# A change to a kernel

A Trainium2 kernel in Tile. Each change is traced through the code before it is run; then its result is given, and at the end why.

## The inputs

From the reference program:

~~~python
D_MODEL = 1024
BATCH = 1
SEQ = 1024
DEPTH = 1
D_MIX = 2 * D_MODEL
SSD_WIDTH = D_MIX // 2
SSD_HEAD_DIM = 64
SSD_HEADS = SSD_WIDTH // SSD_HEAD_DIM
SSD_GROUPS = 2
SSD_HPG = SSD_HEADS // SSD_GROUPS
SSD_STATE = 128
CONV_WIDTH = 4
RET_WIDTH = D_MIX - SSD_WIDTH
RET_HEADS = 8
RET_V_DIM = RET_WIDTH // RET_HEADS
RET_QK_DIM = RET_V_DIM // 2
CHUNK = 128
D_FF = -(-8 * D_MODEL // (3 * 256)) * 256
ROPE_BASE = 10000.0
EPS = 1e-6
DT_MIN = 0.001
DT_MAX = 0.1
BC_WIDTH = SSD_GROUPS * SSD_STATE
CONV_CH = SSD_WIDTH + 2 * BC_WIDTH
QK_WIDTH = RET_HEADS * RET_QK_DIM
PROJ_SIZES = [SSD_WIDTH, CONV_CH, SSD_HEADS, QK_WIDTH, QK_WIDTH, RET_WIDTH, RET_WIDTH]
PROJ_SPLITS = [int(s) for s in np.cumsum(PROJ_SIZES)[:-1]]
D_PROJ = sum(PROJ_SIZES)
kernel_name = "hybrid_ssd_retention_parallel_heads"
_first_inputs = setup_inputs
_narrow_inputs = setup_inputs
~~~

The reference program's inputs, by name, type and shape:

~~~text
x: float32 [1, 1024, 1024]
norm1_w: float32 [1, 1024]
w_in: float32 [1, 1024, 5648]
conv_w: float32 [1, 4, 1536]
conv_b: float32 [1, 1536]
dt_bias: float32 [1, 16]
a_log: float32 [1, 16]
d_skip: float32 [1, 16]
ssd_norm_w: float32 [1, 1024]
ret_norm_w: float32 [1, 1024]
w_out: float32 [1, 2048, 1024]
norm2_w: float32 [1, 1024]
w_gate: float32 [1, 1024, 2816]
w_up: float32 [1, 1024, 2816]
w_down: float32 [1, 2816, 1024]
final_norm_w: float32 [1024]
~~~

## The kernel

This version passes the check below. Parts that the changes do not touch are left out, as marked.

~~~python
from contextlib import ExitStack
import numpy as np
import concourse.bass as bass
import concourse.tile as tile
from concourse import mybir
from concourse._compat import with_exitstack
F32 = mybir.dt.float32
F32R = mybir.dt.float32r
I32 = mybir.dt.int32
AF = mybir.ActivationFunctionType
ALU = mybir.AluOpType
PSUM = bass.MemoryType.PSUM
DRAM = bass.MemoryType.DRAM
P = 128
DM = 1024
SEQ = 1024
TH = 512
NT = TH // P
DFF = 2816
NF = DFF // P
SH, SP_, SG = 16, 64, 2
RH, RD = 8, 64
EPS = 1e-6
C_Z, C_X, C_DT, C_Q, C_K, C_V, C_G = 0, 1024, 2560, 2576, 3088, 3600, 4624
NXB = 12
_o = np.cumsum([0, 128, 128, 128, RH * 128, 8 * 32, 8 * 32, RH, RH, 4])
K_ID, K_TRI, K_SUF, K_RM, K_COS, K_SIN, K_QD, K_KD, K_GC, K_N = [int(v) for v in _o]
# ... lines 28 to 49 left out
_CONST = _constants()
@with_exitstack
def block_kernel(ctx: ExitStack, tc: tile.TileContext, x, norm1_w, w_in, conv_w, conv_b,
# ... lines 53 to 55 left out
    x, w_in, conv_w, w_out = x[0], w_in[0], conv_w[0], w_out[0]
    w_gate, w_up, w_down, out = w_gate[0], w_up[0], w_down[0], out[0]
    sb = ctx.enter_context(tc.tile_pool(name="sb", bufs=1))
    psum = ctx.enter_context(tc.tile_pool(name="psum", bufs=1, space=PSUM))
    dram = ctx.enter_context(tc.tile_pool(name="dram", bufs=1, space=DRAM))
    uid = [0]
    def T(shape, tag, dt=F32, bufs=1):
        uid[0] += 1
        return sb.tile(list(shape), dt, tag=tag, name=f"{tag}_{uid[0]}", bufs=bufs)
    def bank(tag):
        uid[0] += 1
        return psum.tile([P, 512], F32, tag=tag, name=f"{tag}_{uid[0]}", bufs={"L": 5, "M": 3}[tag])
    def dt_(shape, tag, dt=F32):
        return dram.tile(list(shape), dt, tag=tag, name=tag)
    tt, stt, ts = nc.vector.tensor_tensor, nc.vector.scalar_tensor_tensor, nc.vector.tensor_scalar
    act = nc.scalar.activation
    kc = T([P, K_N], "kc")
    rows1 = T([8, P], "rows1")
    rows = T([84, P], "rows")
    nc.scalar.dma_start(kc[:, :K_RM], consts[:, :K_RM])
    nc.scalar.dma_start(rows1, norm1_w[0].rearrange("(k p) -> k p", p=P))
    for r0, n, src in ((0, 8, norm2_w[0].rearrange("(k p) -> k p", p=P)),
                       (8, 48, conv_w.rearrange("j (k p) -> (j k) p", p=P)),
                       (56, 12, conv_b[0].rearrange("(k p) -> k p", p=P)),
                       (68, 8, ret_norm_w[0].rearrange("(k p) -> k p", p=P)),
                       (76, 8, ssd_norm_w[0].rearrange("(k p) -> k p", p=P))):
        nc.gpsimd.dma_start(rows[r0:r0 + n, :], src)
    ident = kc[:, K_ID:K_ID + P]
    tri = kc[:, K_TRI:K_TRI + P]
    hb = T([P, 3 * SH], "hb")
    ones = T([P, P], "ones")
    nc.gpsimd.memset(ones, 1.0)
    def use_small():
        act(hb[:, SH:2 * SH], hb[:, SH:2 * SH], AF.Exp)
        ts(hb[:, SH:2 * SH], hb[:, SH:2 * SH], -1.0, None, op0=ALU.mult)
    def load_small():
        nc.sync.dma_start(kc[:, K_RM:], consts[:, K_RM:])
        for j, src in enumerate((dt_bias, a_log, d_skip)):
            nc.gpsimd.dma_start(hb[:, j * SH:(j + 1) * SH], src[0].partition_broadcast(P))
    dtb = hb[:, 0:SH]
    aneg = hb[:, SH:2 * SH]
    dsk = hb[:, 2 * SH:3 * SH]
    cols = T([P, 92], "cols")
    def make_cols(first):
        b = bank("M")
        src, n, o = (rows1, 8, 0) if first else (rows, 84, 8)
        tc.keep_in_program_order(nc.tensor.transpose(b[:, :n], src, ident[:n, :n]))
        for lo, hi, f in ((0, 8, 1.0),) if first else ((0, 8, 1.0), (8, 76, 0.5), (76, 84, 1.0)):
            act(cols[:, o + lo:o + hi], b[:, lo:hi], AF.Copy, scale=f)
    halo = T([P, NXB, 3], "halo")
    nc.gpsimd.memset(halo, 0.0)
    S = T([P, SG, 512], "S")
    RS = T([P, 4, P], "RS")
    zD = [[dt_([P, DM], f"zD{h}{c}") for c in range(NT)] for h in range(2)]
    vD = [[dt_([P, DM], f"vD{h}{c}") for c in range(NT)] for h in range(2)]
    gD = [[dt_([P, DM], f"gD{h}{c}") for c in range(NT)] for h in range(2)]
    mixD = [[dt_([8, P, TH], f"mixD{h}{s}") for s in range(2)] for h in range(2)]
    rD = [dt_([NT * SH, P], f"rD{h}") for h in range(2)]
    x2D = [[dt_([P, DM], f"x2D{h}{c}") for c in range(NT)] for h in range(2)]
    PRIO = 400
    HT = [f"h{k}" for k in range(8)]
    WS = [f"m{k}" for k in range(6, 14)]
    def mm(o, a, b, start=True, stop=True):
        tc.keep_in_program_order(nc.tensor.matmul(o, a, b, start=start, stop=stop))
    def tr(o, a):
        tc.keep_in_program_order(nc.tensor.transpose(o, a, ident))
    def copy(o, a):
        act(o, a, AF.Copy)
    def rsqrt(dst, src, scale, eps, n):
        w = T([P, 3, 16], "nw", bufs=3)
        v, t, i = w[:, 0, :n], w[:, 1, :n], w[:, 2, :n]
        ts(v, src, scale, eps, op0=ALU.mult, op1=ALU.add)
        ts(i.bitcast(I32), v.bitcast(I32), 1, None, op0=ALU.logical_shift_right)
        ts(dst.bitcast(I32), i.bitcast(I32), -1.0, 1597463007.0, op0=ALU.mult, op1=ALU.add)
        ts(v, v, -0.5, None, op0=ALU.mult)
        for _ in range(3):
            tt(t, dst, v, op=ALU.mult)
            tt(t, t, dst, op=ALU.mult)
            stt(dst, t, 1.5, dst, op0=ALU.add, op1=ALU.mult)
    def split(pair, src):
        act(pair[:, 0], src, AF.Copy)
        tt(pair[:, 1], src, pair[:, 0].bitcast(F32), op=ALU.subtract)
    def sumsq(dst, src):
        act(T([P, 512], "u", bufs=2), src, AF.Square, accum_out=dst)
    steps = []
    newest = {}
    hooks = {}
    def at(i, f):
        hooks.setdefault(i, []).append(f)
    def spread(fs, a, b):
        lo, hi = fs[0][0], fs[-1][0]
        for c, f in fs:
            at(a + int((b - a) * (c - lo) / (hi - lo)), f)
    class Block:
        def __init__(self, cm, lhs, srcs, begin, extra=None, pool="L", hold=None):
            self.cm, self.lhs, self.srcs, self.begin, self.extra = cm, lhs, srcs, begin, extra
            self.n = sum(n for _, _, n in srcs)
            self.K = srcs[0][0].shape[0] // P
            self.pool, self.hold = pool, hold
            self.first = len(steps)
            self.raw, self.pair = {}, {}
            steps.extend((self, k) for k in range(self.K))
            self.last = len(steps) - 1
        def load(self, k):
            raw = T([P, 512], "wr", bufs=5)
            o = 0
            for w, c0, n in self.srcs:
                nc.sync.dma_start(raw[:, o:o + n], w[k * P:(k + 1) * P, c0:c0 + n])
                o += n
            self.raw[k] = raw
        def divide(self, k):
            raw, n = self.raw.pop(k), self.n
            if self.hold and k >= self.K - 8:
                pair = T([P, 2, 512], self.hold[k - self.K + 8], F32R)
            else:
                pair = T([P, 2, 512], "wp", F32R, bufs=3)
            newest["act"] = act(pair[:, 0, :n], raw[:, :n], AF.Copy).ins
            newest["dve"] = tt(pair[:, 1, :n], raw[:, :n], pair[:, 0, :n].bitcast(F32),
                               op=ALU.subtract).ins
            self.pair[k] = pair
            if self.extra is not None:
                self.extra(k)
        def three(self, ps, j, k, wp):
            n, a = self.n, self.lhs()[k]
            s = slice(j * P, (j + 1) * P)
            st, sp = k == 0, k == self.K - 1
            if self.cm:
                mm(ps, wp[:, 0, s], a[:, 0, :], st, False)
                mm(ps, wp[:, 0, s], a[:, 1, :], False, False)
                mm(ps, wp[:, 1, s], a[:, 0, :], False, sp)
            else:
                mm(ps[:, :n], a[:, 0, s], wp[:, 0, :n], st, False)
                mm(ps[:, :n], a[:, 0, s], wp[:, 1, :n], False, False)
                mm(ps[:, :n], a[:, 1, s], wp[:, 0, :n], False, sp)
        def run(self, k):
            if k == 0:
                self.evac = self.begin(self)
                self.ps = [bank(self.pool) if self.pool else next(any_bank) for _ in range(4)]
            k0 = self.K - 8
            if self.hold and k >= k0:
                j, q = divmod(k - k0, 2)
                for kk in range(k0 + 4 * q, k0 + 4 * q + 4):
                    self.three(self.ps[j], j, kk, self.pair[kk])
                if q:
                    with tc.high_priority(PRIO):
# ... lines 201 to 208 left out
    def banks():
        while True:
            for t in "LLLLLMMM":
                yield bank(t)
    any_bank = banks()
    def ahead(i):
        n = i + 3
        for b, k in steps[i:i + 9]:
            if b.hold:
                g = b.last - 7
                if g - 3 <= i <= b.last:
                    n = max(n, min(b.last + 1, g + 2 * (i - g + 3)))
        return min(n, len(steps))
# ... lines 222 to 238 left out
    def norm_pieces(get, wcol, tags, res):
        st = {}
        def scale():
            xt, ssq = get()
            rs = T([P, NT], "rs", bufs=2)
# ... lines 244 to 248 left out
        def one(k):
            def f():
                b = bank("M")
                for t in range(NT):
                    tr(b[:, t * P:(t + 1) * P], st["x"][t][:, k * P:(k + 1) * P])
                hp = T([P, 2, TH], tags[k], F32R)
                w = cols[:, wcol + k:wcol + k + 1]
                act(hp[:, 0, :], b, AF.Copy, scale=w)
                stt(hp[:, 1, :], b, w, hp[:, 0, :].bitcast(F32), op0=ALU.mult, op1=ALU.subtract)
                res.append(hp)
            return f
        return scale, [one(k) for k in range(8)]
    def load_x(h):
        xt = []
        ssq = T([P, NT, 2], "ssq2", bufs=2)
        for t in range(NT):
            a = T([P, DM], f"x{t}")
            nc.sync.dma_start(a, x[h * TH + t * P:h * TH + (t + 1) * P, :])
            for b in range(2):
                sumsq(ssq[:, t, b:b + 1], a[:, b * 512:(b + 1) * 512])
            xt.append(a)
        return xt, ssq
    H = [{"hT": []}, {"hT": []}]
    def xbc_block(h, b):
        d = H[h]
        def conv(c, u, dst):
            def f():
                w = [cols[:, 16 + q * NXB + c:16 + q * NXB + c + 1] for q in range(4)]
                act(dst, u[:, 3:], AF.Identity, scale=w[3], bias=cols[:, 64 + c:65 + c])
                for q in range(3):
                    stt(dst, u[:, q:q + TH], w[q], dst, op0=ALU.mult, op1=ALU.add)
                t = T([P, TH], "u", bufs=2)
                act(t, dst, AF.Tanh)
                stt(dst, t, 1.0, dst, op0=ALU.add, op1=ALU.mult)
            return f
        def begin(blk):
            d.setdefault("xbc", [])
            d["xbc"] += [T([P, 2, TH], f"m{2 * b}"), T([P, 2, TH], f"m{2 * b + 1}")]
            us = {}
            def evac(j, ps):
                c = 4 * b + j
                if j % 2 == 0:
                    us[j // 2] = T([P, 2, TH + 3], f"m{14 + j // 2}")
                u = us[j // 2][:, j % 2, :]
                nc.gpsimd.tensor_copy(u[:, :3], halo[:, c, :])
                copy(u[:, 3:], ps[j])
                if h == 0:
                    nc.gpsimd.tensor_copy(halo[:, c, :], u[:, TH:])
                at(blk.last + 1 + 2 * j, conv(c, u, d["xbc"][c // 2][:, c % 2, :]))
            return evac
        return Block(True, lambda: d["hT"], [(w_in, C_X + 512 * b, 512)], begin)
    def spill_block(h, c0, b, dst, hold=None):
        def begin(blk):
            st = {}
            def evac(t, ps):
                if t % 2 == 0:
                    st[t // 2] = T([P, 2, 512], f"x{6 + t // 2}")
                s = st[t // 2][:, t % 2, :]
                copy(s, ps[t])
                nc.sync.dma_start(dst[t][:, b * 512:(b + 1) * 512], s)
            return evac
        return Block(False, lambda: H[h]["hT"], [(w_in, c0 + 512 * b, 512)], begin, hold=hold)
    def qk_block(h, b):
        d = H[h]
        c0, n = ((C_DT, 272), (C_Q + 256, 384), (C_K + 128, 384))[b]
        q0, nq, k0, nk = ((0, 4, 0, 0), (4, 4, 0, 2), (0, 0, 2, 6))[b]
        nh = nq + nk
        np_, p0 = nh // 2, (0, 2, 5)[b]
        def v(a):
            return a.rearrange("p (h j d) -> p h j d", j=2, d=32)
        def begin(blk):
            if b == 0:
                d["qk"] = T([P, 8, TH], "qk")
                d["ktok"] = T([P, NT, RH * RD], "ktok")
                d["dtr"] = T([P, NT, SH], "dtr", bufs=2)
            ev, rr = {}, {}
            def rope(t):
                def f():
                    g = h * NT + t
                    ab = T([P, 2, 512], f"m{14 + t % 2}")
                    A, B = ab[:, 0, :nh * RD], ab[:, 1, :nh * RD]
                    r = rr[t] = ev[t // 2][:, t % 2, :]
                    def bc(k):
                        return kc[:, k + 32 * g:k + 32 * g + 32].unsqueeze(1).unsqueeze(1) \
                            .to_broadcast([P, nh, 2, 32])
                    en = v(r[:, :nh * RD])
                    tt(v(A), en, bc(K_COS), op=ALU.mult)
                    tt(v(B), en, bc(K_SIN), op=ALU.mult)
                    ro = v(r[:, :nh * RD])
                    tt(ro[:, :, 0, :], v(A)[:, :, 0, :], v(B)[:, :, 1, :], op=ALU.subtract)
                    tt(ro[:, :, 1, :], v(B)[:, :, 0, :], v(A)[:, :, 1, :], op=ALU.add)
                    if nk:
                        nc.gpsimd.tensor_tensor(
                            d["ktok"][:, t, k0 * RD:(k0 + nk) * RD].rearrange(
                                "p (h d) -> p h d", d=RD),
                            r[:, nq * RD:nh * RD].rearrange("p (h d) -> p h d", d=RD),
                            kc[:, K_KD + k0:K_KD + k0 + nk].unsqueeze(2).to_broadcast([P, nk, RD]),
                            op=ALU.mult)
                return f
            def turn(t):
                def f():
                    m = bank("M")
                    for j in range(np_):
                        tr(m[:, j * P:(j + 1) * P], rr[t][:, j * P:(j + 1) * P])
                    act(d["qk"][:, p0:p0 + np_, t * P:(t + 1) * P],
                        m[:, :np_ * P].rearrange("p (j q) -> p j q", q=P), AF.Copy)
                return f
            def evac(t, pss):
                ps = pss[t]
                o = 16 if b == 0 else 0
                if b == 0:
                    tt(d["dtr"][:, t, :], ps[:, :SH], dtb, op=ALU.add)
                if t % 2 == 0:
                    ev[t // 2] = T([P, 2, 512], f"x{6 + t // 2}")
                e = ev[t // 2][:, t % 2, :]
                if nq:
                    tt(e[:, :nq * RD].rearrange("p (h d) -> p h d", d=RD),
                       ps[:, o:o + nq * RD].rearrange("p (h d) -> p h d", d=RD),
                       kc[:, K_QD + q0:K_QD + q0 + nq].unsqueeze(2).to_broadcast([P, nq, RD]),
                       op=ALU.mult)
                if nk:
                    act(e[:, nq * RD:nh * RD], ps[:, o + nq * RD:o + nh * RD], AF.Copy)
                at(blk.last + (1, 2, 4, 5)[t], rope(t))
                at(blk.last + (4, 5, 7, 7)[t], turn(t))
            return evac
        return Block(False, lambda: d["hT"], [(w_in, c0, n)], begin)
    def dt_stage(h):
        d = H[h]
        n = NT * SH
        w = T([P, 7, n], "dtw")
        xr = d["dtr"].rearrange("p c h -> p (c h)")
        u, s, s2, q, dA = (w[:, j, :] for j in range(5))
        dt, dte = w[:, 5, :], w[:, 6, :]
        act(u, xr, AF.Abs)
        act(u, u, AF.Exp, scale=-1.0)
        ts(s, u, 2.0, None, op0=ALU.add)
        nc.vector.reciprocal(s, s)
        tt(s, s, u, op=ALU.mult)
        tt(s2, s, s, op=ALU.mult)
        ts(q, s2, 1.0 / 17, None, op0=ALU.mult)
        for m in (15, 13, 11, 9, 7, 5, 3):
            stt(q, q, 1.0 / m, s2, op0=ALU.add, op1=ALU.mult)
        stt(q, q, 1.0, s, op0=ALU.add, op1=ALU.mult)
        ts(u, xr, 0.0, None, op0=ALU.max)
        stt(dt, q, 2.0, u, op0=ALU.mult, op1=ALU.add)
        tt(dA.rearrange("p (c h) -> p c h", h=SH), dt.rearrange("p (c h) -> p c h", h=SH),
           aneg.unsqueeze(1).to_broadcast([P, NT, SH]), op=ALU.mult)
        d["dt"], d["dte"], d["dA"] = dt, dte, dA
    def cs_stage(h):
        d = H[h]
        n = NT * SH
        dA = d["dA"]
        b = bank("M")
        mm(b[:, 0:n], tri, dA)
        mm(b[:, n:2 * n], kc[:, K_SUF:K_SUF + P], dA)
        mm(b[:, 2 * n:3 * n], ones, dA)
        mm(b[:n, 3 * n:3 * n + P], dA, tri)
        a = T([n, P], "at")
        nc.vector.tensor_copy(a, b[:n, 3 * n:3 * n + P])
        nc.sync.dma_start(rD[h], a)
        ex = T([P, 4, n], "ex", bufs=2)
        nc.vector.tensor_copy(ex[:, 0, :], b[:, :n])
        act(ex[:, 1:4, :], b[:, :3 * n].rearrange("p (j n) -> p j n", n=n), AF.Exp)
        tt(d["dte"], d["dt"], ex[:, 2, :], op=ALU.mult)
        d["ex"] = ex
    def hbc(a, c, g, n=SP_):
        o = c * SH + g * 8
        return a[:, o:o + 8].unsqueeze(2).to_broadcast([P, 8, n])
    def v8(a, n=SP_):
        return a.rearrange("p (h d) -> p h d", d=n)
    def ring(tags):
        i = [0]
        def W(shape):
            i[0] += 1
            return T(shape, tags[(i[0] - 1) % len(tags)])
        return W
    def ssd_pieces(h, W):
        d = H[h]
        st = {}
        def s0(c, g):
            def f():
                r0 = c * SH + g * 8
                E = st["E", c, g] = W([P, 8, P])
                nc.sync.dma_start(E, rD[h][r0:r0 + 8, :].partition_broadcast(P))
                if g == 0:
                    z = T([P, DM], f"x{4 + c % 2}")
                    nc.sync.dma_start(z, zD[h][c])
                    tz = W([P, DM])
                    act(tz, z, AF.Tanh, scale=0.5)
                    stt(z, tz, 1.0, z, op0=ALU.add, op1=ALU.mult)
                    st[c] = z, T([P, 2], "ss", bufs=2)
            return f
        def s1(c, g):
            def f():
                ex, xbc = d["ex"], d["xbc"]
                cs = slice(c * P, (c + 1) * P)
                r0 = c * SH + g * 8
                E = st.pop(("E", c, g))
                bT, cT = xbc[4][:, g, cs], xbc[5][:, g, cs]
                bc = bank("M")
                tr(bc[:, :P], bT)
                mm(bc[:, P:2 * P], bT, cT)
                b2 = W([P, 1024])
                btok, cbm, xdte = b2[:, 0:P], b2[:, P:2 * P], b2[:, 512:1024]
                act(btok, bc[:, :P], AF.Copy)
                tt(cbm, bc[:, P:2 * P], tri, op=ALU.mult)
                xp = bank("M")
                for j in range(4):
                    ch = 4 * g + j
                    tr(xp[:, j * P:(j + 1) * P], xbc[ch // 2][:, ch % 2, cs])
                xw = W([P, 2, 512])
                xd, xdt = xw[:, 0, :], xw[:, 1, :]
                tt(v8(xdt), v8(xp), hbc(d["dt"], c, g), op=ALU.mult)
                for q in range(8):
                    hs = slice(q * SP_, (q + 1) * SP_)
                    act(xdte[:, hs], xp[:, hs], AF.Copy, scale=d["dte"][:, r0 + q:r0 + q + 1])
                    act(xd[:, hs], xp[:, hs], AF.Copy, scale=dsk[:, 8 * g + q:8 * g + q + 1])
                for q in range(8):
                    ts(E[:, q, :], E[:, q, :], ex[:, 0, r0 + q:r0 + q + 1], 0.0,
                       op0=ALU.subtract, op1=ALU.min)
                act(E, E, AF.Exp)
                tt(E, E, cbm.unsqueeze(1).to_broadcast([P, 8, P]), op=ALU.mult)
                st[c, g] = E, btok, xdte, xd, xdt, cT
            return f
        def s2(c, g):
            def f():
                ex = d["ex"]
                z, ss = st[c]
                E, btok, xdte, xd, xdt, cT = st.pop((c, g))
                first = h == 0 and c == 0
                yp = bank("M")
                for q in range(8):
                    mm(yp[:, q * SP_:(q + 1) * SP_], E[:, q, :], xdt[:, q * SP_:(q + 1) * SP_])
                y = T([P, 512], "u", bufs=2)
                if first:
                    tt(y, yp, xd, op=ALU.add)
                else:
                    yo = bank("M")
                    mm(yo, cT, S[:, g, :])
                    tt(v8(y), v8(yo), hbc(ex[:, 1, :], c, g), op=ALU.mult)
                    tt(y, yp, y, op=ALU.add)
                    tt(y, y, xd, op=ALU.add)
                zg = z[:, g * 512:(g + 1) * 512]
                tt(zg, y, zg, op=ALU.mult)
                act(y, zg, AF.Square, accum_out=ss[:, g:g + 1])
                if not (h == 1 and c == NT - 1):
                    sp = bank("M")
                    mm(sp, btok, xdte)
                    if first:
                        nc.vector.tensor_copy(S[:, g, :], sp)
                    else:
                        tt(v8(S[:, g, :]), v8(S[:, g, :]), hbc(ex[:, 3, :], c, g), op=ALU.mult)
                        tt(S[:, g, :], S[:, g, :], sp, op=ALU.add)
                if g == 1:
                    rs = T([P, 2], "rs2", bufs=2)
                    rsqrt(rs, ss, 1.0 / 512, 4 * EPS, 2)
                    for q in range(SG):
                        zq = z[:, q * 512:(q + 1) * 512]
                        ts(zq, zq, rs[:, q:q + 1], None, op0=ALU.mult)
            return f
        def s3(c):
            def f():
                z, _ = st.pop(c)
                o = W([P, 8, P])
                for g in range(SG):
                    m = bank("M")
                    for j in range(4):
                        i = 4 * g + j
                        tr(m[:, j * P:(j + 1) * P], z[:, i * P:(i + 1) * P])
                    act(o[:, 4 * g:4 * g + 4, :], m.rearrange("p (j q) -> p j q", q=P), AF.Copy)
                nc.sync.dma_start(mixD[h][0][:, :, c * P:(c + 1) * P].rearrange("j p q -> p j q"),
                                  o)
            return f
        o = []
        for c in range(NT):
            o += [(c - 0.2, s0(c, 0)), (c, s1(c, 0)), (c + 0.05, s0(c, 1)), (c + 0.27, s1(c, 1)),
                  (c + 0.5, s2(c, 0)), (c + 0.78, s2(c, 1)), (c + 1.4, s3(c))]
        return sorted(o, key=lambda q: q[0])
    def ret_pieces(h, W):
        d = H[h]
        st = {}
        def r1(c):
            def f():
                qk = d["qk"]
                cs = slice(c * P, (c + 1) * P)
                v = T([P, DM], f"x{2 * (c % 2)}")
                nc.sync.dma_start(v, vD[h][c])
                gr = T([P, DM], f"x{2 * (c % 2) + 1}")
                nc.sync.dma_start(gr, gD[h][c])
                gate = W([P, DM])
                act(gate, gr, AF.Tanh, scale=0.5)
                stt(gate, gate, 1.0, gr, op0=ALU.add, op1=ALU.mult)
                sc = W([P, RH, P])
                for b in range(2):
                    m = bank("M")
                    r = slice(64 * b, 64 * b + 64)
                    for j in range(4):
                        mm(m[:, j * P:(j + 1) * P], qk[r, 4 + j, cs], qk[r, j, cs])
                    tt(sc[:, 4 * b:4 * b + 4, :].rearrange("p j q -> p (j q)"), m,
                       kc[:, K_RM + 512 * b:K_RM + 512 * (b + 1)], op=ALU.mult)
                st[c] = v, gate, sc
            return f
        def r2(c):
            def f():
                qk, ktok = d["qk"], d["ktok"]
                cs = slice(c * P, (c + 1) * P)
                first = h == 0 and c == 0
                v, gate, sc = st.pop(c)
                yn = W([P, RH, P])
                bs = T([P, RH, 6], "bs", bufs=2)
                for b in range(2):
                    m = bank("M")
                    r = slice(64 * b, 64 * b + 64)
                    for j in range(4):
                        q = 2 * j + b
                        o = m[:, j * P:(j + 1) * P]
                        mm(o, sc[:, 4 * b + j, :], v[:, q * P:(q + 1) * P], True, first)
                        if not first:
                            mm(o, qk[r, j, cs], RS[r, j, :], False, True)
                    yb = yn.rearrange("p (j b) q -> p j b q", b=2)[:, :, b, :]
                    act(yb, m.rearrange("p (j q) -> p j q", q=P), AF.Copy)
                if not (h == 1 and c == NT - 1):
                    sp = bank("M")
                    for q in range(RH):
                        r = slice(64 * (q % 2), 64 * (q % 2) + 64)
                        mm(sp[r, (q // 2) * P:(q // 2 + 1) * P],
                           ktok[:, c, q * RD:(q + 1) * RD], v[:, q * P:(q + 1) * P])
                    if first:
                        nc.vector.tensor_copy(RS.rearrange("p j q -> p (j q)"), sp)
                    else:
                        for p in range(4):
                            stt(RS[:, p, :], RS[:, p, :], kc[:, K_GC + p:K_GC + p + 1],
                                sp[:, p * P:(p + 1) * P], op0=ALU.mult, op1=ALU.add)
                for q in range(RH):
                    nc.vector.bn_stats(out=bs[:, q, :], in_=yn[:, q, :])
                mv = T([P, 4, RH], "mv", bufs=2)
                mu, va, dd, rs = (mv[:, j, :] for j in range(4))
                tt(mu, bs[:, :, 1], bs[:, :, 4], op=ALU.add)
                ts(mu, mu, 0.5, None, op0=ALU.mult)
                tt(dd, bs[:, :, 1], bs[:, :, 4], op=ALU.subtract)
                tt(dd, dd, dd, op=ALU.mult)
                tt(va, bs[:, :, 2], bs[:, :, 5], op=ALU.add)
                ts(va, va, 1.0 / P, None, op0=ALU.mult)
                stt(va, dd, 0.25, va, op0=ALU.mult, op1=ALU.add)
                rsqrt(rs, va, 1.0, EPS, RH)
                for q in range(RH):
                    ts(yn[:, q, :], yn[:, q, :], mu[:, q:q + 1], rs[:, q:q + 1],
                       op0=ALU.subtract, op1=ALU.mult)
                yf = yn.rearrange("p j q -> p (j q)")
                tt(yf, yf, gate, op=ALU.mult)
                st[c] = yn
            return f
        def r3(c):
            def f():
                yn = st.pop(c)
                o = W([P, 8, P])
                for b in range(2):
                    m = bank("M")
                    for j in range(4):
                        tr(m[:, j * P:(j + 1) * P], yn[:, 4 * b + j, :])
                    act(o[:, 4 * b:4 * b + 4, :], m.rearrange("p (j q) -> p j q", q=P), AF.Copy)
                nc.sync.dma_start(mixD[h][1][:, :, c * P:(c + 1) * P].rearrange("j p q -> p j q"),
                                  o)
            return f
        o = []
        for c in range(NT):
            o += [(c, r1(c)), (c + 0.35, r2(c)), (c + 1.15, r3(c))]
        return sorted(o, key=lambda q: q[0])
    def out_blocks(h):
        d = H[h]
        def extra(k):
            raw = T([P, 512], "wr", bufs=5)
            nc.sync.dma_start(raw, mixD[h][k // 8][k % 8])
            pair = T([P, 2, TH], f"m{k}", F32R)
            w = cols[:, 84 + k:85 + k] if k < 8 else cols[:, 68 + k:69 + k]
            act(pair[:, 0], raw, AF.Copy, scale=w)
            stt(pair[:, 1], raw, w, pair[:, 0].bitcast(F32), op0=ALU.mult, op1=ALU.subtract)
            d.setdefault("mix", []).append(pair)
        def begin(b):
            def f(blk):
                cs = slice(b * 512, (b + 1) * 512)
                if b == 0:
                    d["x2"] = [T([P, DM], f"x{4 * (1 - h) + t}") for t in range(NT)]
                    d["ssq"] = T([P, NT, 2], "ssq2", bufs=2)
                    for t in range(NT):
                        nc.sync.dma_start(d["x2"][t], x[h * TH + t * P:h * TH + (t + 1) * P, :])
                def evac(t, ps):
                    xr = d["x2"][t]
                    tt(xr[:, cs], ps[t], xr[:, cs], op=ALU.add)
                    nc.sync.dma_start(x2D[h][t][:, cs], xr[:, cs])
                    sumsq(d["ssq"][:, t, b:b + 1], xr[:, cs])
                return evac
            return f
        for b in range(2):
            yield Block(False, lambda: d["mix"], [(w_out, b * 512, 512)], begin(b),
                        extra if b == 0 else None)
    def gate_up_block(h, b):
        d = H[h]
        def begin(blk):
            if b == 0:
                d["aT"] = [T([P, 2, TH], f"m{k}", F32R) for k in range(16)]
                q1 = T([P, 4, 2, TH], "qk", F32R)
                q2 = T([P, 2, 2, TH], "ktok", F32R)
                d["aT"] += [q1[:, k] for k in range(4)] + [q2[:, k] for k in range(2)]
            def evac(j, ps):
                if j < 2:
                    return
                f = 2 * b + j - 2
                g, u = ps[j - 2], ps[j]
                if j == 2:
                    t = T([P, 2, TH], "S")
                    t, a = t[:, 0, :], t[:, 1, :]
                else:
                    t, a = T([P, TH], "u", bufs=2), T([P, TH], "u", bufs=2)
                act(t, g, AF.Tanh, scale=0.5)
                stt(t, t, 1.0, g, op0=ALU.add, op1=ALU.mult)
                stt(a, u, 0.5, t, op0=ALU.mult, op1=ALU.mult)
                split(d["aT"][f], a)
            return evac
        return Block(True, lambda: d["hT2"], [(w_gate, 256 * b, 256), (w_up, 256 * b, 256)], begin,
                     pool=None)
    def down_block(h, b):
        d = H[h]
        def begin(blk):
            cs = slice(b * 512, (b + 1) * 512)
            if b == 0:
                d["x3"] = [T([P, DM], f"x{4 * (1 - h) + t}") for t in range(NT)]
                d["ssq3"] = T([P, NT, 2], "fq", bufs=2)
                for t in range(NT):
                    nc.sync.dma_start(d["x3"][t], x2D[h][t])
            def evac(t, ps):
                xr, ssq = d["x3"][t], d["ssq3"]
                tt(xr[:, cs], ps[t], xr[:, cs], op=ALU.add)
                sumsq(ssq[:, t, b:b + 1], xr[:, cs])
                if b == 1:
                    s = T([P, 2], "fs", bufs=4)
                    tt(s[:, 0:1], ssq[:, t, 0:1], ssq[:, t, 1:2], op=ALU.add)
                    rsqrt(s[:, 1:2], s[:, 0:1], 1.0 / DM, EPS, 1)
                    stt(xr, xr, s[:, 1:2], wbf[0], op0=ALU.mult, op1=ALU.mult)
                    nc.sync.dma_start(out[h * TH + t * P:h * TH + (t + 1) * P, :], xr)
            return evac
        return Block(False, lambda: d["aT"], [(w_down, b * 512, 512)], begin,
                     hold=HT if h == 1 and b == 1 else None)
    wbf = []
    def in_blocks(h):
        m = {"z0": lambda: spill_block(h, C_Z, 0, zD[h], [f"m{k}" for k in range(8)]
                                       if h == 0 else None),
             "z1": lambda: spill_block(h, C_Z, 1, zD[h])}
        for b in range(3):
            m[f"c{b}"] = lambda b=b: xbc_block(h, b)
            m[f"q{b}"] = lambda b=b: qk_block(h, b)
        for b in range(2):
            m[f"v{b}"] = lambda b=b: spill_block(h, C_V, b, vD[h])
            m[f"g{b}"] = lambda b=b: spill_block(h, C_G, b, gD[h])
        order = ("z0 q0 c0 q1 c1 q2 c2 z1 v0 v1 g0 g1", "z0 c0 z1 c1 c2 q0 q1 v0 q2 v1 g0 g1")[h]
        return {n: m[n]() for n in order.split()}
    for h in range(2):
        H[h]["I"] = in_blocks(h)
    for h in range(2):
        H[h]["O"] = list(out_blocks(h))
    for h in range(2):
        d = H[h]
        d["GU"] = [gate_up_block(h, b) for b in range(NF // 2)]
        d["D"] = [down_block(h, b) for b in range(2)]
    A0 = H[0]["I"]["z0"]
    xin = [T([P, DM], f"x{t}") for t in range(NT)]
    H[0]["hT"] += [T([P, 2, TH], HT[k], F32R) for k in range(8)]
    def first_load(t):
        nc.sync.dma_start(xin[t], x[t * P:(t + 1) * P, :])
    def first_norm(t):
        q = T([P, 4], "fs", bufs=4)
        for b in range(2):
            sumsq(q[:, b:b + 1], xin[t][:, b * 512:(b + 1) * 512])
        tt(q[:, 2:3], q[:, 0:1], q[:, 1:2], op=ALU.add)
        rsqrt(q[:, 3:4], q[:, 2:3], 1.0 / DM, EPS, 1)
        ts(xin[t], xin[t], q[:, 3:4], None, op0=ALU.mult)
    def first_turn(t):
        for g in range(2):
            b = bank("M")
            for j in range(4):
                k = 4 * g + j
                tr(b[:, j * P:(j + 1) * P], xin[t][:, k * P:(k + 1) * P])
            for j in range(4):
                k = 4 * g + j
                hp = H[0]["hT"][k][:, :, t * P:(t + 1) * P]
                w, o = cols[:, k:k + 1], b[:, j * P:(j + 1) * P]
                act(hp[:, 0, :], o, AF.Copy, scale=w)
                stt(hp[:, 1, :], o, w, hp[:, 0, :].bitcast(F32), op0=ALU.mult, op1=ALU.subtract)
    first_load(0)
    for k in range(2):
        A0.load(k)
    first_load(1)
    for k in range(2, 4):
        A0.load(k)
    for t in (2, 3):
        first_load(t)
    issued[0] = 4
    first_norm(0)
    make_cols(True)
    first_turn(0)
    load_small()
    def late_small():
        with tc.issue_after(newest["act"]), tc.issue_after(newest["dve"]):
            use_small()
            make_cols(False)
    at(12, late_small)
    for t in range(1, NT):
        at(2 * t - 2, lambda t=t: first_norm(t))
        at(2 * t - 1, lambda t=t: first_turn(t))
    I0, I1 = H[0]["I"], H[1]["I"]
    s0 = I0["z1"].first
    at(s0 + 1, lambda: dt_stage(0))
    at(s0 + 6, lambda: cs_stage(0))
    spread(ssd_pieces(0, ring(WS)), s0 + 8, I0["g1"].last - 2)
    s1 = I1["q1"].first
    at(s1 + 1, lambda: dt_stage(1))
    at(s1 + 6, lambda: cs_stage(1))
    spread(ssd_pieces(1, ring(WS)), s1 + 8, I1["g1"].last - 2)
    got = {}
    def ld():
        got["x"] = load_x(1)
    at(I0["g0"].first, ld)
    scale, ks = norm_pieces(lambda: got["x"], 0, HT, H[1]["hT"])
    at(I0["g1"].first - 1, scale)
    for k in range(8):
        at(I0["g1"].first + k + (k < 7), ks[k])
    spread(ret_pieces(0, ring(WS)), I1["z0"].first + 2, I1["q0"].last - 1)
    spread(ret_pieces(1, ring(HT)), H[0]["O"][0].first + 2, H[0]["O"][1].last - 2)
    for h in range(2):
        d = H[h]
        d["hT2"] = []
        scale, ks = norm_pieces(lambda d=d: (d["x2"], d["ssq"]), 8, HT, d["hT2"])
        s0 = (H[1]["O"][0] if h == 0 else H[0]["D"][0]).first
        at(s0 + 2, scale)
        for k in range(8):
            at(s0 + 5 + 2 * k, ks[k])
    def load_final():
        wbf.append(T([P, DM], "wb0"))
        nc.gpsimd.dma_start(wbf[0], final_norm_w.partition_broadcast(P))
    at(H[0]["GU"][2].first, load_final)
    run_all(0, len(steps))
_INS = ['x', 'norm1_w', 'w_in', 'conv_w', 'conv_b', 'dt_bias', 'a_log', 'd_skip', 'ssd_norm_w',
        'ret_norm_w', 'w_out', 'norm2_w', 'w_gate', 'w_up', 'w_down', 'final_norm_w']
_OUTS = [((1, 1024, 1024), 'float32')]
def kernel(**inputs):
    import concourse.bacc as _bacc
    from concourse.bass_utils import run_bass_kernel_spmd as _run
    nc = _bacc.Bacc("TRN2", target_bir_lowering=False, num_devices=1)
    arrays, args = {}, []
    for name in _INS + ["consts"]:
        a = np.ascontiguousarray(_CONST if name == "consts" else inputs[name])
        arrays[f"in_{name}_dram"] = a
        args.append(nc.dram_tensor(f"in_{name}_dram", a.shape, mybir.dt.from_np(a.dtype),
                                   kind="ExternalInput").ap())
    for i, (shape, dtype) in enumerate(_OUTS):
        dt = mybir.dt.from_np(np.dtype(dtype))
        args.append(nc.dram_tensor(f"out_{i}_dram", shape, dt, kind="ExternalOutput").ap())
# ... lines 806 to 811 left out
~~~

## The check

Each version is built for the chip and then run in the instruction-level simulator with its race detector on. The run must end, and the outputs must be finite and agree with the reference within bounds. A version can fail by a data race, a semaphore race, a deadlock, NaN or inf, wrong values, a read of memory that it has not written, or a refusal by the build. The simulator fills memory that was never written with NaN and refuses most reads of bytes that still belong to an earlier tile. Tile gives a tile its slot at its first write; tiles of one tag take their slots in the order in which the code first writes them, while other ready work may be reordered; a deadlock over slots is found when the kernel is built. The race detector takes semaphore waits and drains, with what follows from them, as order. Queue order serves between TensorE's matmuls and transposes, except in the row-tile case below; on another engine it does not order a compute instruction's write after an earlier compute instruction's read, whatever the distance. It also counts as data races, when nothing orders them, two engines on one PSUM bank and 32-partition quadrant, reads included; two matmuls from different row tiles of one tiling mode into one bank and quadrant; and two Pool instructions in which different Q7 cores both read or both write the same 16 partitions, the cores being counted from each operand's start partition. A wait on an engine's compute instruction covers its earlier compute instructions. Most reads of SBUF or PSUM bytes last written under another tensor's name are refused, padding included.

## Change 1, to the kernel above

~~~diff
--- before.py
+++ after.py
@@ -82,7 +82,8 @@
         nc.gpsimd.dma_start(rows[r0:r0 + n, :], src)
     ident = kc[:, K_ID:K_ID + P]
     tri = kc[:, K_TRI:K_TRI + P]
-    hb = T([P, 3 * SH], "hb")
+    hb = T([P, 2 * SH], "hb")
+    dcol = T([P, 8], "dcol")
     ones = T([P, P], "ones")
     nc.gpsimd.memset(ones, 1.0)
     def use_small():
@@ -90,11 +91,14 @@
         ts(hb[:, SH:2 * SH], hb[:, SH:2 * SH], -1.0, None, op0=ALU.mult)
     def load_small():
         nc.sync.dma_start(kc[:, K_RM:], consts[:, K_RM:])
-        for j, src in enumerate((dt_bias, a_log, d_skip)):
+        for j in range(2):
+            nc.gpsimd.dma_start(dcol[64 * j:64 * j + 64, :],
+                                d_skip[0].rearrange("(k j) -> j k", j=2)[j]
+                                .partition_broadcast(64))
+        for j, src in enumerate((dt_bias, a_log)):
             nc.gpsimd.dma_start(hb[:, j * SH:(j + 1) * SH], src[0].partition_broadcast(P))
     dtb = hb[:, 0:SH]
     aneg = hb[:, SH:2 * SH]
-    dsk = hb[:, 2 * SH:3 * SH]
     cols = T([P, 92], "cols")
     def make_cols(first):
         b = bank("M")
@@ -106,7 +110,7 @@
     nc.gpsimd.memset(halo, 0.0)
     S = T([P, SG, 512], "S")
     RS = T([P, 4, P], "RS")
-    zD = [[dt_([P, DM], f"zD{h}{c}") for c in range(NT)] for h in range(2)]
+    zD = [[dt_([4, P, TH], f"zD{h}{b}") for b in range(2)] for h in range(2)]
     vD = [[dt_([P, DM], f"vD{h}{c}") for c in range(NT)] for h in range(2)]
     gD = [[dt_([P, DM], f"gD{h}{c}") for c in range(NT)] for h in range(2)]
     mixD = [[dt_([8, P, TH], f"mixD{h}{s}") for s in range(2)] for h in range(2)]
@@ -147,10 +151,12 @@
         for c, f in fs:
             at(a + int((b - a) * (c - lo) / (hi - lo)), f)
     class Block:
-        def __init__(self, cm, lhs, srcs, begin, extra=None, pool="L", hold=None):
+        def __init__(self, cm, lhs, srcs, begin, extra=None, pool="L", hold=None,
+                     r0=0, K=None):
             self.cm, self.lhs, self.srcs, self.begin, self.extra = cm, lhs, srcs, begin, extra
             self.n = sum(n for _, _, n in srcs)
-            self.K = srcs[0][0].shape[0] // P
+            self.K = K or srcs[0][0].shape[0] // P
+            self.r0 = r0
             self.pool, self.hold = pool, hold
             self.first = len(steps)
             self.raw, self.pair = {}, {}
@@ -160,7 +166,7 @@
             raw = T([P, 512], "wr", bufs=5)
             o = 0
             for w, c0, n in self.srcs:
-                nc.sync.dma_start(raw[:, o:o + n], w[k * P:(k + 1) * P, c0:c0 + n])
+                nc.sync.dma_start(raw[:, o:o + n], w[(self.r0 + k) * P:(self.r0 + k + 1) * P, c0:c0 + n])
                 o += n
             self.raw[k] = raw
         def divide(self, k):
@@ -176,7 +182,7 @@
             if self.extra is not None:
                 self.extra(k)
         def three(self, ps, j, k, wp):
-            n, a = self.n, self.lhs()[k]
+            n, a = self.n, self.lhs()[self.r0 + k]
             s = slice(j * P, (j + 1) * P)
             st, sp = k == 0, k == self.K - 1
             if self.cm:
@@ -282,8 +288,8 @@
                 stt(dst, t, 1.0, dst, op0=ALU.add, op1=ALU.mult)
             return f
         def begin(blk):
-            d.setdefault("xbc", [])
-            d["xbc"] += [T([P, 2, TH], f"m{2 * b}"), T([P, 2, TH], f"m{2 * b + 1}")]
+            d.setdefault("xbc", [None] * 6)
+            d["xbc"][2 * b:2 * b + 2] = [T([P, 2, TH], f"m{2 * b + q}") for q in range(2)]
             us = {}
             def evac(j, ps):
                 c = 4 * b + j
@@ -297,6 +303,18 @@
                 at(blk.last + 1 + 2 * j, conv(c, u, d["xbc"][c // 2][:, c % 2, :]))
             return evac
         return Block(True, lambda: d["hT"], [(w_in, C_X + 512 * b, 512)], begin)
+    def z_block(h, b):
+        def begin(blk):
+            st = {}
+            def evac(j, ps):
+                if j % 2 == 0:
+                    st[j // 2] = T([P, 2, 512], f"x{6 + j // 2}")
+                s = st[j // 2][:, j % 2, :]
+                act(s, ps[j], AF.Tanh, scale=0.5)
+                stt(s, s, 1.0, ps[j], op0=ALU.add, op1=ALU.mult)
+                nc.sync.dma_start(zD[h][b][j], s)
+            return evac
+        return Block(True, lambda: H[h]["hT"], [(w_in, C_Z + 512 * b, 512)], begin)
     def spill_block(h, c0, b, dst, hold=None):
         def begin(blk):
             st = {}
@@ -430,26 +448,28 @@
                 r0 = c * SH + g * 8
                 E = st["E", c, g] = W([P, 8, P])
                 nc.sync.dma_start(E, rD[h][r0:r0 + 8, :].partition_broadcast(P))
+            return f
+        def sz(c, g):
+            def f():
                 if g == 0:
-                    z = T([P, DM], f"x{4 + c % 2}")
-                    nc.sync.dma_start(z, zD[h][c])
-                    tz = W([P, DM])
-                    act(tz, z, AF.Tanh, scale=0.5)
-                    stt(z, tz, 1.0, z, op0=ALU.add, op1=ALU.mult)
-                    st[c] = z, T([P, 2], "ss", bufs=2)
+                    st[c] = T([P, 8, P], f"x{4 + c % 2}")
+                nc.sync.dma_start(
+                    st[c][:, 4 * g:4 * g + 4, :],
+                    zD[h][g][:, :, c * P:(c + 1) * P].rearrange("j p q -> p j q"))
             return f
         def s1(c, g):
             def f():
                 ex, xbc = d["ex"], d["xbc"]
                 cs = slice(c * P, (c + 1) * P)
                 r0 = c * SH + g * 8
+                first = h == 0 and c == 0
                 E = st.pop(("E", c, g))
                 bT, cT = xbc[4][:, g, cs], xbc[5][:, g, cs]
                 bc = bank("M")
                 tr(bc[:, :P], bT)
                 mm(bc[:, P:2 * P], bT, cT)
-                b2 = W([P, 1024])
-                btok, cbm, xdte = b2[:, 0:P], b2[:, P:2 * P], b2[:, 512:1024]
+                b2 = T([P, 2, P], "bc", bufs=2)
+                btok, cbm = b2[:, 0, :], b2[:, 1, :]
                 act(btok, bc[:, :P], AF.Copy)
                 tt(cbm, bc[:, P:2 * P], tri, op=ALU.mult)
                 xp = bank("M")
@@ -457,72 +477,82 @@
                     ch = 4 * g + j
                     tr(xp[:, j * P:(j + 1) * P], xbc[ch // 2][:, ch % 2, cs])
                 xw = W([P, 2, 512])
-                xd, xdt = xw[:, 0, :], xw[:, 1, :]
+                xdte, xdt = xw[:, 0, :], xw[:, 1, :]
                 tt(v8(xdt), v8(xp), hbc(d["dt"], c, g), op=ALU.mult)
                 for q in range(8):
                     hs = slice(q * SP_, (q + 1) * SP_)
                     act(xdte[:, hs], xp[:, hs], AF.Copy, scale=d["dte"][:, r0 + q:r0 + q + 1])
-                    act(xd[:, hs], xp[:, hs], AF.Copy, scale=dsk[:, 8 * g + q:8 * g + q + 1])
+                C = None
+                if not first:
+                    C = W([P, 8, P])
+                    act(C, E, AF.Exp)
+                    tt(C, C, cT.unsqueeze(1).to_broadcast([P, 8, P]), op=ALU.mult)
                 for q in range(8):
                     ts(E[:, q, :], E[:, q, :], ex[:, 0, r0 + q:r0 + q + 1], 0.0,
                        op0=ALU.subtract, op1=ALU.min)
                 act(E, E, AF.Exp)
                 tt(E, E, cbm.unsqueeze(1).to_broadcast([P, 8, P]), op=ALU.mult)
-                st[c, g] = E, btok, xdte, xd, xdt, cT
+                st[c, g] = E, C, btok, xdte, xdt
             return f
         def s2(c, g):
             def f():
-                ex = d["ex"]
-                z, ss = st[c]
-                E, btok, xdte, xd, xdt, cT = st.pop((c, g))
-                first = h == 0 and c == 0
+                ex, xbc = d["ex"], d["xbc"]
+                cs = slice(c * P, (c + 1) * P)
+                z = st[c]
+                E, C, btok, xdte, xdt = st.pop((c, g))
                 yp = bank("M")
-                for q in range(8):
-                    mm(yp[:, q * SP_:(q + 1) * SP_], E[:, q, :], xdt[:, q * SP_:(q + 1) * SP_])
+                for j in range(4):
+                    for src, dec in ((xdt, E), (S[:, g, :], C)):
+                        if dec is None:
+                            continue
+                        for b in range(2):
+                            q = 2 * j + b
+                            mm(yp[64 * b:64 * b + 64, j * P:(j + 1) * P],
+                               src[:, q * SP_:(q + 1) * SP_], dec[:, q, :],
+                               dec is E, dec is C or C is None)
                 y = T([P, 512], "u", bufs=2)
-                if first:
-                    tt(y, yp, xd, op=ALU.add)
-                else:
-                    yo = bank("M")
-                    mm(yo, cT, S[:, g, :])
-                    tt(v8(y), v8(yo), hbc(ex[:, 1, :], c, g), op=ALU.mult)
-                    tt(y, yp, y, op=ALU.add)
-                    tt(y, y, xd, op=ALU.add)
-                zg = z[:, g * 512:(g + 1) * 512]
+                for j in range(4):
+                    ch = 4 * g + j
+                    js = slice(j * P, (j + 1) * P)
+                    stt(y[:, js], xbc[ch // 2][:, ch % 2, cs], dcol[:, ch:ch + 1], yp[:, js],
+                        op0=ALU.mult, op1=ALU.add)
+                zg = z[:, 4 * g:4 * g + 4, :].rearrange("p j q -> p (j q)")
                 tt(zg, y, zg, op=ALU.mult)
-                act(y, zg, AF.Square, accum_out=ss[:, g:g + 1])
+                act(y, zg, AF.Square)
+                tt(y[:, :256], y[:, :256], y[:, 256:], op=ALU.add)
+                q2 = T([P, P], "q2", bufs=3)
+                tt(q2, y[:, :P], y[:, P:2 * P], op=ALU.add)
+                st["q2", c, g] = q2
                 if not (h == 1 and c == NT - 1):
                     sp = bank("M")
                     mm(sp, btok, xdte)
-                    if first:
+                    if C is None:
                         nc.vector.tensor_copy(S[:, g, :], sp)
                     else:
                         tt(v8(S[:, g, :]), v8(S[:, g, :]), hbc(ex[:, 3, :], c, g), op=ALU.mult)
                         tt(S[:, g, :], S[:, g, :], sp, op=ALU.add)
                 if g == 1:
-                    rs = T([P, 2], "rs2", bufs=2)
-                    rsqrt(rs, ss, 1.0 / 512, 4 * EPS, 2)
-                    for q in range(SG):
-                        zq = z[:, q * 512:(q + 1) * 512]
-                        ts(zq, zq, rs[:, q:q + 1], None, op0=ALU.mult)
+                    nc.sync.dma_start(
+                        mixD[h][0][:, :, cs].rearrange("j p q -> p j q"), st.pop(c))
             return f
         def s3(c):
             def f():
-                z, _ = st.pop(c)
-                o = W([P, 8, P])
+                if c == 0:
+                    d["ss"] = T([P, SG, NT], "ss", bufs=2)
+                b = bank("M")
                 for g in range(SG):
-                    m = bank("M")
-                    for j in range(4):
-                        i = 4 * g + j
-                        tr(m[:, j * P:(j + 1) * P], z[:, i * P:(i + 1) * P])
-                    act(o[:, 4 * g:4 * g + 4, :], m.rearrange("p (j q) -> p j q", q=P), AF.Copy)
-                nc.sync.dma_start(mixD[h][0][:, :, c * P:(c + 1) * P].rearrange("j p q -> p j q"),
-                                  o)
-            return f
+                    mm(b[:, g:g + 1], st.pop(("q2", c, g)), ones[:, :1])
+                act(d["ss"][:, :, c], b[:, :SG], AF.Copy)
+            return f
+        seq = [(c, g) for c in range(NT) for g in range(SG)]
+        if h == 0:
+            seq[:4] = (0, 0), (1, 0), (0, 1), (1, 1)
         o = []
-        for c in range(NT):
-            o += [(c - 0.2, s0(c, 0)), (c, s1(c, 0)), (c + 0.05, s0(c, 1)), (c + 0.27, s1(c, 1)),
-                  (c + 0.5, s2(c, 0)), (c + 0.78, s2(c, 1)), (c + 1.4, s3(c))]
+        for i, (c, g) in enumerate(seq):
+            p = 0.5 * i
+            o += [(p - 0.2, s0(c, g)), (p, s1(c, g)), (p + 0.25, sz(c, g)), (p + 0.55, s2(c, g))]
+            if g == 1:
+                o.append((p + 0.95, s3(c)))
         return sorted(o, key=lambda q: q[0])
     def ret_pieces(h, W):
         d = H[h]
@@ -624,24 +654,32 @@
             act(pair[:, 0], raw, AF.Copy, scale=w)
             stt(pair[:, 1], raw, w, pair[:, 0].bitcast(F32), op0=ALU.mult, op1=ALU.subtract)
             d.setdefault("mix", []).append(pair)
-        def begin(b):
+        def begin(b, i):
             def f(blk):
                 cs = slice(b * 512, (b + 1) * 512)
-                if b == 0:
+                if b == 0 and i == 0:
                     d["x2"] = [T([P, DM], f"x{4 * (1 - h) + t}") for t in range(NT)]
                     d["ssq"] = T([P, NT, 2], "ssq2", bufs=2)
                     for t in range(NT):
                         nc.sync.dma_start(d["x2"][t], x[h * TH + t * P:h * TH + (t + 1) * P, :])
+                    d["rs"] = T([P, SG, NT], "rs2", bufs=2)
+                    rsqrt(d["rs"].rearrange("p g c -> p (g c)"),
+                          d["ss"].rearrange("p g c -> p (g c)"), 1.0 / 512, 4 * EPS, SG * NT)
                 def evac(t, ps):
                     xr = d["x2"][t]
+                    if i < 2:
+                        stt(xr[:, cs], ps[t], d["rs"][:, i, t:t + 1], xr[:, cs],
+                            op0=ALU.mult, op1=ALU.add)
+                        return
                     tt(xr[:, cs], ps[t], xr[:, cs], op=ALU.add)
                     nc.sync.dma_start(x2D[h][t][:, cs], xr[:, cs])
                     sumsq(d["ssq"][:, t, b:b + 1], xr[:, cs])
                 return evac
             return f
         for b in range(2):
-            yield Block(False, lambda: d["mix"], [(w_out, b * 512, 512)], begin(b),
-                        extra if b == 0 else None)
+            for i, (r0, K) in enumerate(((0, 4), (4, 4), (8, 8))):
+                yield Block(False, lambda: d["mix"], [(w_out, b * 512, 512)], begin(b, i),
+                            (lambda k, r0=r0: extra(r0 + k)) if b == 0 else None, r0=r0, K=K)
     def gate_up_block(h, b):
         d = H[h]
         def begin(blk):
@@ -691,16 +729,16 @@
                      hold=HT if h == 1 and b == 1 else None)
     wbf = []
     def in_blocks(h):
-        m = {"z0": lambda: spill_block(h, C_Z, 0, zD[h], [f"m{k}" for k in range(8)]
-                                       if h == 0 else None),
-             "z1": lambda: spill_block(h, C_Z, 1, zD[h])}
+        m = {}
         for b in range(3):
             m[f"c{b}"] = lambda b=b: xbc_block(h, b)
             m[f"q{b}"] = lambda b=b: qk_block(h, b)
         for b in range(2):
-            m[f"v{b}"] = lambda b=b: spill_block(h, C_V, b, vD[h])
+            m[f"z{b}"] = lambda b=b: z_block(h, b)
+            m[f"v{b}"] = lambda b=b: spill_block(
+                h, C_V, b, vD[h], [f"m{k}" for k in range(8)] if h == b == 0 else None)
             m[f"g{b}"] = lambda b=b: spill_block(h, C_G, b, gD[h])
-        order = ("z0 q0 c0 q1 c1 q2 c2 z1 v0 v1 g0 g1", "z0 c0 z1 c1 c2 q0 q1 v0 q2 v1 g0 g1")[h]
+        order = ("v0 q0 c2 q1 c0 q2 c1 z0 z1 v1 g0 g1", "z0 c0 z1 c1 c2 q0 q1 v0 q2 v1 g0 g1")[h]
         return {n: m[n]() for n in order.split()}
     for h in range(2):
         H[h]["I"] = in_blocks(h)
@@ -710,7 +748,7 @@
         d = H[h]
         d["GU"] = [gate_up_block(h, b) for b in range(NF // 2)]
         d["D"] = [down_block(h, b) for b in range(2)]
-    A0 = H[0]["I"]["z0"]
+    A0 = H[0]["I"]["v0"]
     xin = [T([P, DM], f"x{t}") for t in range(NT)]
     H[0]["hT"] += [T([P, 2, TH], HT[k], F32R) for k in range(8)]
     def first_load(t):
@@ -756,7 +794,7 @@
         at(2 * t - 2, lambda t=t: first_norm(t))
         at(2 * t - 1, lambda t=t: first_turn(t))
     I0, I1 = H[0]["I"], H[1]["I"]
-    s0 = I0["z1"].first
+    s0 = I0["z0"].first
     at(s0 + 1, lambda: dt_stage(0))
     at(s0 + 6, lambda: cs_stage(0))
     spread(ssd_pieces(0, ring(WS)), s0 + 8, I0["g1"].last - 2)
@@ -773,7 +811,7 @@
     for k in range(8):
         at(I0["g1"].first + k + (k < 7), ks[k])
     spread(ret_pieces(0, ring(WS)), I1["z0"].first + 2, I1["q0"].last - 1)
-    spread(ret_pieces(1, ring(HT)), H[0]["O"][0].first + 2, H[0]["O"][1].last - 2)
+    spread(ret_pieces(1, ring(HT)), H[0]["O"][0].first + 2, H[0]["O"][-1].last - 2)
     for h in range(2):
         d = H[h]
         d["hT2"] = []
~~~

### Trace

1. The diff, in order.
- `hb` shrinks to 32 columns; new `dcol` [128,8] is filled by two gpsimd DMAs; `dsk` goes.
- `zD` becomes two [4,128,512] DRAM tiles per half.
- `Block` takes `r0` and `K`, used in `load` and `three`.
- `xbc` becomes a six-entry list filled by index.
- New `z_block`: channel-major z with its gate, tags x6/x7.
- ssd pieces: new `sz`; tag `bc` (2); ring tiles `xw`, `C`; transposed `yp`; `q2` (3); `ss`; no final transposes; new order for h=0.
- `out_blocks`: three blocks per column half (K 4, 4, 8), with `rs2` applied at evacuation.
- Order: v0 first with the hold tags, c2 before c0 and c1, z0 and z1 after c1.

2. `dcol`: does each partition hold its own head's skip? `rearrange("(k j) -> j k", j=2)[j]` picks heads 2k+j, broadcast to partitions 64j..64j+63. So dcol[64j+p, k] = D[2k+j]. Both halves are written before ssd starts. The source has a stride of two elements, which the Trainium skill describes as one descriptor per element: 64·8 = 512 per DMA, slow but small. `hb` reads stop at column 32.

3. h=0 order, 8 steps per block: v0, q0, c2, q1, c0, q2, c1, z0, z1, v1, g0, g1. v0 holds m0..m7; c2 creates m4/m5 at its step 0, after v0's last matmul. q and c still alternate, so m14/m15 pass from rope to conv as before. With z0.first = s0, c1's convs are hooked at s0, +2, +4, +6. `dt_stage` at +1 needs q0's `dtr`; `cs_stage` is at +6. The first `s0` piece is at +8, so all six `xbc` entries are filled. `halo` is indexed by c = 4b+j, so order does not matter.

4. Is zD read before its block writes it? h=0 spreads from s0+8 to s0+37, 29 steps over a key span of 4.65. sz(0,0), key 0.25: int(0.45·6.237) = 2, step s0+10; z0 ends at s0+7. Piece 1 is (1,0), key 0.75: step s0+13, again reading zD[0][0]. Piece 2 is (0,1), key 1.25: int(9.04) = 9, step s0+17; z1 ends at s0+15. The swapped sequence is what keeps every g=1 read late. In h=1 both z blocks end long before. The evacuation line of `run` is left out, but rope and conv hooks start at `blk.last + 1`, placing evacuation no later than that.

5. z tiles: x4 for c=0, x5 for c=1. sz(2,0) at key 2.25 retakes x4; c=0 is sent to mixD at key 1.55. sz(3,0) at 3.25 follows c=1's send at 2.05. Both halves are loaded before the [128,8,128] send, so no unwritten half leaves.

6. Ring of eight: E_i at key p-0.2, xw_i and C_i at p, last reads at p+0.55. Before s2(1), at most E1, xw1, C1, E2, xw2, C2 are live, six tiles. E3 comes at 1.3, after s2(1) at 1.05. `bc`: s1(i+1) makes two live, and s2(i) frees one before s1(i+2). `q2`: (0,0), (1,0), (0,1) fill three slots; s3(0) at 1.95 frees two before s2(1,1) at 2.05. No slot cycle appears.

7. Matmuls of s2. For j=0: E into partitions 0-63 (start), E into 64-127 (start), then C into each without start. A start clears the whole bank over only its two quadrants, so the b=1 start leaves b=0's bits. At j=1 the start clears bits of j=0, whose sums are complete, and data stays. For C None, start and stop are both true. K is 128 everywhere, so these are column tiles, not row tiles; sharing a bank is allowed.

8. Values. lhsT `xdt` [s,64] against E [s,l] gives y[p,l], the transpose of the old result. C is exp(cs_l)·cT[n,l], taken from E before E is altered; S^T C equals the old decayed term. S is read before its update, per g in order c=0,1,2,3. Partition 64b+p of block j is channel 128j+64b+p, matching z, `dcol` and mixD. `stt` has one PSUM tensor, `yp`; its other inputs are in SBUF, legal for VectorE.

9. Norm. Squares of four blocks fold 512→256→128 into `q2`; `mm(b[:, g:g+1], q2, ones[:, :1])` gives token sums. g=1's start clears bits only, leaving g=0's data for the copy. `ss` for c=0..3 is complete before the O blocks. `rsqrt` gets n=8, within its 16. The factor per token and group commutes with w_out rows 0-511 and 512-1023; the column weight is applied in `extra`. Retention rows have no factor.

10. Out blocks: `extra(r0 + k)` appends mix entries 0..15 in order, and `lhs()[self.r0 + k]` matches the weight rows. i=0 and i=1 add scaled sums to `x2`; i=2 adds retention, then stores and squares. Total steps stay 32, and `O[-1].last` is the former end. `k0` is negative only where hold is None. h=1: s2(7) falls near s1+41, before `extra` can retake m0 near s1+45.

11. Space, padded to 32 bytes. kc 7776, rows1/rows 1024, hb 128, dcol 32, ones 512, cols 384, halo 160, S 4096, RS 2048: 16160. nw 576, u 4096, wr 10240, wp 12288: 43360. h tags 32768, m tags 57344+8256, x tags 32768: 174496. qk 16384, ktok 8192, dtr 512, dtw 1792, at 512, ex 2048: 203936. Small tiles ss, rs2, bs, mv, rs, ssq2, fq, fs: 1088, giving 205024. wb0 4096, bc 2048, q2 1536: 212704, against about 212,800. That leaves about 100 bytes; `norm_pieces` is partly left out and may hold a small tile.

12. Weighing: no order, slot, flag or index fault was found. The riskiest new access is the zD[0][1] read by sz(0,1), closed by `seq[:4] = (0, 0), (1, 0), (0, 1), (1, 1)`. The narrow space margin and the strided `dcol` source remain as build risks. The forecast is a pass.

Verdict before the run: it passes the check (chance of passing: 84 in 100).

### Result

The version passed the check.

## Why change 1 passed

A near version produced NaN or inf:

~~~text
NonfiniteError: zD0_82 has 65536 nan elements, 50%
~~~

From that version to this one (the hunks that bear on the fault; 2 others are left out):

~~~diff
--- before.py
+++ after.py
@@ -111,5 +111,5 @@
     S = T([P, SG, 512], "S")
     RS = T([P, 4, P], "RS")
-    zD = [dt_([8, P, TH], f"zD{h}") for h in range(2)]
+    zD = [[dt_([4, P, TH], f"zD{h}{b}") for b in range(2)] for h in range(2)]
     vD = [[dt_([P, DM], f"vD{h}{c}") for c in range(NT)] for h in range(2)]
     gD = [[dt_([P, DM], f"gD{h}{c}") for c in range(NT)] for h in range(2)]
@@ -313,5 +313,5 @@
                 act(s, ps[j], AF.Tanh, scale=0.5)
                 stt(s, s, 1.0, ps[j], op0=ALU.add, op1=ALU.mult)
-                nc.sync.dma_start(zD[h][4 * b + j], s)
+                nc.sync.dma_start(zD[h][b][j], s)
             return evac
         return Block(True, lambda: H[h]["hT"], [(w_in, C_Z + 512 * b, 512)], begin)
@@ -449,8 +449,12 @@
                 E = st["E", c, g] = W([P, 8, P])
                 nc.sync.dma_start(E, rD[h][r0:r0 + 8, :].partition_broadcast(P))
+            return f
+        def sz(c, g):
+            def f():
                 if g == 0:
-                    z = T([P, 8, P], f"x{4 + c % 2}")
-                    nc.sync.dma_start(z, zD[h][:, :, c * P:(c + 1) * P].rearrange("j p q -> p j q"))
-                    st[c] = z
+                    st[c] = T([P, 8, P], f"x{4 + c % 2}")
+                nc.sync.dma_start(
+                    st[c][:, 4 * g:4 * g + 4, :],
+                    zD[h][g][:, :, c * P:(c + 1) * P].rearrange("j p q -> p j q"))
             return f
         def s1(c, g):
@@ -541,8 +545,13 @@
                 act(d["ss"][:, :, c], b[:, :SG], AF.Copy)
             return f
+        seq = [(c, g) for c in range(NT) for g in range(SG)]
+        if h == 0:
+            seq[:4] = (0, 0), (1, 0), (0, 1), (1, 1)
         o = []
-        for c in range(NT):
-            o += [(c - 0.2, s0(c, 0)), (c, s1(c, 0)), (c + 0.05, s0(c, 1)), (c + 0.27, s1(c, 1)),
-                  (c + 0.5, s2(c, 0)), (c + 0.78, s2(c, 1)), (c + 1.4, s3(c))]
+        for i, (c, g) in enumerate(seq):
+            p = 0.5 * i
+            o += [(p - 0.2, s0(c, g)), (p, s1(c, g)), (p + 0.25, sz(c, g)), (p + 0.55, s2(c, g))]
+            if g == 1:
+                o.append((p + 0.95, s3(c)))
         return sorted(o, key=lambda q: q[0])
     def ret_pieces(h, W):
~~~

The easiest break was reading z back from DRAM before `z1` had produced its half. The half-0 pieces start at s0+8, while `z1` runs from s0+8 to s0+15.

In the near version, `s0(0, 0)` fell on s0+8 and loaded all eight blocks of `zD[h]` for 128 tokens: 8·128·128 = 131072 elements. Only `z0`'s four blocks existed. The other 4·128·128 = 65536 are the message's "65536 nan elements, 50%". The message names `zD0`. The count alone does not tell the c=0 load from the c=1 load, whose key 0.8 gives int(1.0·29/4.6) = 6 and so s0+14, also before `z1` ends; the c=0 load is the first of the two in the code.

The passing version splits the buffer by block and loads each group in `sz`. With `seq[:4] = (0, 0), (1, 0), (0, 1), (1, 1)`, the first two reads of `zD[0][0]` land on s0+10 and s0+13, and the first read of `zD[0][1]` on int(1.45·29/4.65) = 9, so s0+17. Without the swap, (0,1) would have key 0.75 and land on s0+13, before `z1` ends.

The deciding rule comes from the code and the check: a read depends only on a write already traced, and unwritten memory is NaN.

The trace in hindsight. The forecast was right. Step 4 decided it, by running the spread arithmetic against `z1`'s last step; the near version's message confirms that hazard. Step 4 rested on the left-out evacuation in `run`, inferred from the `blk.last + 1` hooks. Step 11's total of 212704 bytes recounts correctly, leaving about 100 below about 212,800, with `norm_pieces` partly unseen. The pass settles the build doubts on space and on the strided `dcol` source, as well as the slot order of the ring, `bc` and `q2`. The descriptor cost of `dcol` on a chip is not run.

To carry over. When a change lets a consumer start while a spilled DRAM buffer is still being produced, compute the trace step of every read from the spread keys and compare it with the last step of the block that writes exactly those bytes.
